# A change to a kernel

A Trainium2 kernel in Tile. Each change is traced through the code before it is run; then its result is given, and at the end why.

## The inputs

From the reference program:

~~~python
D_MODEL = 1024
BATCH = 1
SEQ = 256
DEPTH = 2
CTX_LEN = 256
GRID_W = 64
N_DIFF_HEADS = 4
DIFF_HEAD_DIM = 64
DIFF_V_DIM = 2 * DIFF_HEAD_DIM
DIFF_WIDTH = N_DIFF_HEADS * DIFF_V_DIM
ROPE_FREQS = DIFF_HEAD_DIM // 4
ROPE_THETA = 10000.0
Q_BLOCK = 128
POOL_WINDOWS = (2, 4, 8, 16)
N_POOL_GROUPS = len(POOL_WINDOWS)
POOL_GROUP_DIM = D_MODEL // 8
POOL_WIDTH = N_POOL_GROUPS * POOL_GROUP_DIM
MIX_WIDTH = DIFF_WIDTH + POOL_WIDTH
MIX_IN_WIDTH = 3 * DIFF_WIDTH + POOL_WIDTH
CONV_WIDTH = 31
CONV_CH = D_MODEL
D_FF = 2816
N_MOD = 9
N_EVEN = (DEPTH + 1) // 2
N_ODD = DEPTH // 2
ALPHA = (2.0 * DEPTH) ** 0.25
BETA = (8.0 * DEPTH) ** -0.25
FFN_HALF = 0.5
LN_EPS = 1e-5
kernel_name = 'hybrid_diffattn_pool_conformer_dit'
_first_inputs = setup_inputs
~~~

The reference program's inputs, by name, type and shape:

~~~text
x: float32 [1, 256, 1024]
c: float32 [1, 1024]
ctx: float32 [1, 256, 1024]
c_ctx: float32 [1024]
w_ada: float32 [2, 1024, 9216]
b_ada: float32 [2, 9216]
ln_g: float32 [2, 3, 1024]
ln_b: float32 [2, 3, 1024]
w_ffn_in: float32 [2, 2, 1024, 5632]
w_ffn_out: float32 [2, 2, 2816, 1024]
w_mix_in: float32 [1, 1024, 2048]
w_mix_out: float32 [1, 1024, 1024]
lam_q1: float32 [1, 64]
lam_k1: float32 [1, 64]
lam_q2: float32 [1, 64]
lam_k2: float32 [1, 64]
subln_g: float32 [1, 128]
w_pool: float32 [1, 4, 128, 128]
pool_scale: float32 [1, 512]
w_c1: float32 [1, 1024, 2048]
b_c1: float32 [1, 2048]
w_dw: float32 [1, 31, 1024]
b_dw: float32 [1, 1024]
conv_ln_g: float32 [1, 1024]
conv_ln_b: float32 [1, 1024]
w_c2: float32 [1, 1024, 1024]
b_c2: float32 [1, 1024]
~~~

## The kernel

This version passes the check below. Parts that the changes do not touch are left out, as marked.

~~~python
import math
from contextlib import ExitStack
import concourse.bass as bass
import concourse.tile as tile
from concourse import mybir
from concourse.masks import make_identity
from concourse._compat import with_exitstack
F32 = mybir.dt.float32
F32R = mybir.dt.float32r
AF = mybir.ActivationFunctionType
ALU = mybir.AluOpType
AX = mybir.AxisListType
PSUM = bass.MemoryType.PSUM
P = 128
D = 1024
KT = D // P
SEQ = 256
DFF = 2816
NFF = DFF // P
NH = 4
DEPTH = 2
EPS = 1e-5
ALPHA = (2.0 * DEPTH) ** 0.25
TAPS = 31
HALO = TAPS // 2
WINS = (2, 4, 8, 16)
HOLD = 5
HP = 700
NSEL = 24
NADA = 3
DVE_CONV = 5
SHARE = 18
CO = {}
_n = 0
for _name, _w in (("c", 8), ("cc", 8), ("lng", 48), ("lnb", 48), ("cvg", 8), ("cvb", 8), ("bc1", 16), ("bdw", 8),
                  ("psc", 4), ("sub", 1), ("bad", 16)):
    CO[_name] = _n
    _n += _w
NCOL = _n
@with_exitstack
def body(ctx: ExitStack, tc: tile.TileContext, out, a):
    nc = tc.nc
    act, dve, pool, pe = nc.scalar, nc.vector, nc.gpsimd, nc.tensor
    const = ctx.enter_context(tc.tile_pool(name="const", bufs=1))
    rawp = ctx.enter_context(tc.tile_pool(name="rawp", bufs=3))
    wp = ctx.enter_context(tc.tile_pool(name="wp", bufs=6))
    tp = ctx.enter_context(tc.tile_pool(name="tp", bufs=2))
    colp = ctx.enter_context(tc.tile_pool(name="colp", bufs=1))
    rowp = ctx.enter_context(tc.tile_pool(name="rowp", bufs=1))
    mmp = ctx.enter_context(tc.tile_pool(name="mmp", bufs=5, space=PSUM))
    trp = ctx.enter_context(tc.tile_pool(name="trp", bufs=2, space=PSUM))
    adp = ctx.enter_context(tc.tile_pool(name="adp", bufs=1, space=PSUM))
    def mmt(name):
        return mmp.tile([P, 512], F32, tag="mm", name=name)
    def trt(name):
        return trp.tile([P, 512], F32, tag="tr", name=name)
    cols = const.tile([P, NCOL], F32, name="cols")
    nc.sync.dma_start(cols, a["cols"])
    ident = const.tile([P, P], F32, name="ident")
    make_identity(nc, ident)
    ones = const.tile([P, P], F32R, name="ones")
    dve.memset(ones.bitcast(F32), 1.0)
    SEL = const.tile([P, NSEL + P], F32R, name="SEL")
    dve.memset(SEL.bitcast(F32), 0.0)
    dve.memset(SEL.bitcast(F32)[:, NSEL:NSEL + 1], 1.0)
    mhalf = const.tile([P, 4], F32, name="mhalf")
    dve.memset(mhalf, -0.5)
    binit = const.tile([P, 512], F32, name="binit")
    pool.memset(binit, 0.0)
    def col(name, i=0, n=1):
        return cols[:, CO[name] + i: CO[name] + i + n]
    sc = const.tile([P, 16], F32, name="sc")
    act.activation(sc, col("c", 0, 16), AF.Silu)
    XH = const.tile([P, KT, 512], F32R, name="XH")
    XL = const.tile([P, KT, 512], F32R, name="XL")
    h = [const.tile([P, D], F32, name=f"h{t}") for t in range(2)]
    jobs = []
    loaded = []
    ready = []
    taken = [0]
    def w_add(src, widths):
        jobs.append((src, widths))
    def pump_load(n):
        while len(loaded) < min(n, len(jobs)):
            i = len(loaded)
            src, widths = jobs[i]
            tot = sum(widths)
            r = rawp.tile([P, 2048], F32, tag="raw", name=f"raw{i}")
            dst = r[:, :tot]
            if len(src.shape) == 3:
                dst = dst.rearrange("p (q f) -> p q f", q=src.shape[1])
            nc.sync.dma_start(dst, src)
            loaded.append(r)
    qmap = []
    alt = {}
    def spare(pool, q0, n, tag, **kw):
        for q in range(q0, q0 + n):
            alt[q] = lambda name: pool.tile([P, 1024], F32R, tag=tag or name[:2] + "x", name=name, **kw)
    def pump_split(n):
        while len(ready) < min(n, len(qmap)):
            q = len(ready)
            ji, off, w = qmap[q]
            pump_load(ji + 1)
            r = loaded[ji]
            wh, wl = (alt[q](f"{x}{q}") if q in alt else wp.tile([P, 1024], F32R, tag=x, name=f"{x}{q}") for x in ("wh", "wl"))
            act.copy(wh[:, :w], r[:, off:off + w])
            dve.tensor_tensor(wl[:, :w], r[:, off:off + w], wh[:, :w].bitcast(F32), ALU.subtract)
            ready.append((wh, wl))
    def wnext(ahead=5):
        q = taken[0]
        taken[0] += 1
        pump_load(qmap[q][0] + 3)
        pump_split(q + ahead)
        return ready[q]
    def add_ffn(l, i, T, parts):
        for ks in parts:
            for ff in range(ks[0], ks[1], 2):
                if T == 2 and ff == 0:
                    for hh in range(2):
                        w_add(a["wfl"][2 * l + i - 1, :, hh * 2048:(hh + 1) * 2048], (1024, 1024))
                elif T == 4:
                    for j in range(2):
                        w_add(a["wfi"][l, i, ff + j].rearrange("u p f -> p u f"), (1024, 1024))
                else:
                    for u in range(2):
                        w_add(a["wfi"][l, i, ff:ff + 2, u].rearrange("j p f -> p j f"), (1024, 1024))
            for n in range(2):
                for k0 in range(ks[0], ks[1], 4):
                    nk = min(4, ks[1] - k0)
                    w_add(a["wfo"][l, i, n, :, k0 * 512:(k0 + nk) * 512], (1024,) * (nk // 2))
    PARTS4 = ((0, 8), (8, 16), (16, 22))
# ... lines 132 to 154 left out
    add_ffn(1, 1, 2, PARTS2)
    for ji, (_, widths) in enumerate(jobs):
        off = 0
        for w in widths:
            qmap.append((ji, off, w))
            off += w
    def mm3(ps, lh, ll, rh, rl, first, last):
        pe.matmul(ps, lh, rh, start=first, stop=False)
        pe.matmul(ps, lh, rl, start=False, stop=False)
        pe.matmul(ps, ll, rh, start=False, stop=last)
    def split(dh, dl, src):
        act.copy(dh, src)
        dve.tensor_tensor(dl, src, dh.bitcast(F32), ALU.subtract)
    mcol = {}
    mrow = {}
    bg = []
    cur_ada = [None]
    vid, vrow = {}, {}
    def ada_jobs(l, v, streams, gate=None):
        if gate is None:
            for s in streams:
                vid[l, v, s] = len(vid)
        for ch in range(2):
            st = {}
            def load(q, ch=ch, st=st):
                adap = cur_ada[0]
                st["raw", q] = adap.tile([P, 1024], F32, tag="adaraw", name=f"ada{l}{v}{ch}{q}", bufs=NADA)
                nc.sync.dma_start(st["raw", q], a["wada"][l, v, ch, q // 2, :, (q % 2) * 1024:(q % 2 + 1) * 1024])
            def unit(q, ch=ch, st=st):
                if q == 0:
                    o = v * D + ch * 512
                    nc.sync.dma_start(binit[0:1, :], a["b_ada"][l:l + 1, o:o + 512])
                    for s in streams:
                        st[s] = cur_ada[0].tile([P, 512], F32, tag="acc", name=f"acc{l}{v}{ch}{s}")
                for s in streams:
                    for k in range(2):
                        kk = q * 2 + k
                        src = binit if kk == 0 else st[s]
                        dve.scalar_tensor_tensor(st[s], st["raw", q][:, k * 512:(k + 1) * 512],
                                                 sc[:, s * 8 + kk: s * 8 + kk + 1], src, ALU.mult, ALU.add)
            def parts(ch=ch, st=st):
                adap = cur_ada[0]
                for s in streams:
                    ah = adap.tile([P, 512], F32R, tag="ah", bufs=1, name=f"ah{l}{v}{ch}{s}")
                    al = adap.tile([P, 512], F32R, tag="al", bufs=1, name=f"al{l}{v}{ch}{s}")
                    act.copy(ah, st[s])
                    pool.tensor_tensor(al, st[s], ah.bitcast(F32), ALU.subtract)
                    st["hl", s] = ah, al
            def fin(ch=ch, st=st, parts=parts):
                parts()
                for s in streams:
                    ah, al = st["hl", s]
                    if gate is not None:
                        if ch == 0:
                            mrow[l, v, s] = (rowp if v == 5 else cur_ada[0]).tile([P, D], F32, tag=f"grow{s}", name=f"grow{l}{v}{s}", bufs=1)
                        ps = trt(f"adps{l}{v}{ch}{s}")
                        pe.matmul(ps, ones, ah, start=True, stop=False)
                        pe.matmul(ps, ones, al, start=False, stop=True)
                        act.mul(mrow[l, v, s][:, ch * 512:(ch + 1) * 512], ps, gate)
                    else:
                        if not vrow:
                            vrow["ps"] = adp.tile([P, 512], F32, tag="ad", name="vrows")
                        r = 2 * vid[l, v, s] + ch
                        sel = SEL[:, NSEL - r:NSEL - r + P]
                        pe.matmul(vrow["ps"], sel, ah, start=r == 0, stop=False)
                        pe.matmul(vrow["ps"], sel, al, start=False, stop=r == NSEL - 1)
            for q in range(4):
                bg.append((lambda load=load, q=q: load(q), lambda unit=unit, q=q: unit(q), len(streams)))
            bg.append((None, fin, 0))
    def vec_cols():
        assert 2 * len(vid) == NSEL
        rows = cur_ada[0].tile([NSEL, 512], F32, tag="acc", name="vrow_sb")
        act.copy(rows, vrow["ps"][0:NSEL, :])
        tr = trt("vrow_tr")[:, 0:4 * NSEL]
        for j in range(4):
            pe.transpose(tr[:, j * NSEL:(j + 1) * NSEL], rows[:, j * P:(j + 1) * P], ident[0:NSEL, 0:NSEL])
        mc = colp.tile([P, NSEL // 2, 2, 4], F32, name="mc")
        dve.tensor_copy(mc, tr.rearrange("p (j v c) -> p v c j", j=4, c=2))
        for key, i in vid.items():
            mcol[key] = mc[:, i].rearrange("p c j -> p (c j)")
    rate = [0.0, 0.0]
    def bg_one():
        for pre, _, _ in bg[:NADA]:
            if pre is not None and id(pre) not in done:
                done[id(pre)] = pre
                pre()
        bg.pop(0)[1]()
    done = {}
    def pace(n):
        rate[0], rate[1] = sum(w for _, _, w in bg) / n, 0.0
    def bgstep():
        rate[1] += rate[0]
        while bg and rate[1] >= bg[0][2]:
            rate[1] -= bg[0][2]
            bg_one()
    bst = {}
    def ln_part(key, i, n, src):
        if key not in bst:
            bst[key] = tp.tile([P, n, 6], F32, tag="bst", name=f"bst{key}")
        dve.bn_stats(bst[key][:, i, :], src)
    def ln_scale(key):
        mv = tp.tile([P, 2], F32, tag="mv", name=f"mv{key}")
        dve.bn_aggr(mv, bst[key])
        rs = tp.tile([P, 1], F32, tag="rs", name=f"rs{key}")
        pool.tensor_scalar(rs, mv[:, 1:2], EPS, None, ALU.add)
        last_pow[0] = pool.tensor_tensor(rs, rs, mhalf[:, 0:1], ALU.pow)
        return mv, rs
    def ln_norm(t, key):
        mv, rs = ln_scale(key)
        for n in range(2):
            sl = slice(n * 512, (n + 1) * 512)
            dve.tensor_scalar(h[t][:, sl], h[t][:, sl], mv[:, 0:1], rs, ALU.subtract, ALU.mult)
    xmp = [None, 1]
    def to_x(src_of, tok0, A, B, func, name):
        xm = xmp[0].tile([P, KT, P], F32, tag="xm", bufs=xmp[1], name="xm" + name)
        for half in range(2):
            tr = trt(f"tr{name}{half}")
            for j in range(4):
                k = half * 4 + j
                pe.transpose(tr[:, j * P:(j + 1) * P], src_of[:, k * P:(k + 1) * P], ident)
            for j in range(4):
                k = half * 4 + j
                if func == AF.Identity and j % 2 == 0:
                    dve.tensor_scalar(xm[:, k, :], tr[:, j * P:(j + 1) * P], A[:, k:k + 1], B[:, k:k + 1], ALU.mult, ALU.add)
                else:
                    act.activation(xm[:, k, :], tr[:, j * P:(j + 1) * P], func, bias=B[:, k:k + 1], scale=A[:, k:k + 1])
            sl = slice(half * 4, half * 4 + 4)
            split(XH[:, sl, tok0:tok0 + P], XL[:, sl, tok0:tok0 + P], xm[:, sl, :])
    def mod_cols(l, v, s, ln):
        li, i = ln
        sh, scl = mcol[l, v, s], mcol[l, v + 1, s]
        A = colp.tile([P, 8], F32, name=f"mA{l}{v}{s}")
        B = colp.tile([P, 8], F32, name=f"mB{l}{v}{s}")
        o = (li * 3 + i) * 8
        pool.tensor_scalar(B, scl, 1.0, None, ALU.add)
        pool.tensor_tensor(A, B, col("lng", o, 8), ALU.mult)
        pool.tensor_tensor(B, B, col("lnb", o, 8), ALU.mult)
        pool.tensor_tensor(B, B, sh, ALU.add)
        return A, B
    later = []
    last_pow = [None]
    def affine(t, l, i, eng):
        for j, key in enumerate(("ln_g", "ln_b")):
            row = rowp.tile([P, D], F32, tag="lnrow", name=f"{key}{l}{i}{t}")
            pool.dma_start(row, a[key][l, i].partition_broadcast(P))
            for n in range(2):
                sl = slice(n * 512, (n + 1) * 512)
                eng.tensor_tensor(h[t][:, sl], h[t][:, sl], row[:, sl], (ALU.mult, ALU.add)[j])
    def flush(after=None):
        with tc.issue_after((after or last_pow[0]).ins):
            while later:
                later.pop(0)()
    def evac(ps, t, n, G, last, alpha, name, key=None):
        sl = slice(n * 512, (n + 1) * 512)
        tmp = tp.tile([P, 512], F32, tag="t2", bufs=3, name="ev" + name)
        dve.tensor_tensor(tmp, ps, G[:, sl], ALU.mult)
        if alpha != 1.0:
            dve.scalar_tensor_tensor(h[t][:, sl], h[t][:, sl], alpha, tmp, ALU.mult, ALU.add)
        else:
            (dve if last else pool).tensor_tensor(h[t][:, sl], h[t][:, sl], tmp, ALU.add)
        if key is not None:
            ln_part(key, n, 2, h[t][:, sl])
    def out_mm(ps, t, lh, ll, tok0, k, kk, w, first, last):
        wh, wl = w
        sl = slice(tok0 + t * P, tok0 + (t + 1) * P)
        ws = slice(kk * 512, (kk + 1) * 512)
        mm3(ps, lh[:, k, sl], ll[:, k, sl], wh[:, ws], wl[:, ws], first, last)
    def ffn(st, l, i, T, parts, gv, prep, finish, lead):
        nm = f"f{l}{i}"
        W = T * P
        gp = st.enter_context(tc.tile_pool(name="gp" + nm, bufs=1))
        xmp[:] = gp, 1
        nk = 8 if T == 4 else 16
        GH = gp.tile([P, nk, W], F32R, name="GH" + nm)
        GL = gp.tile([P, nk, W], F32R, name="GL" + nm)
        if T == 2 and (l, i) != (DEPTH - 1, 1):
            spare(gp, taken[0] + 66 - HOLD, 2, None, bufs=2)
        def gslice(q, n, sl):
            if q < nk:
                return GH[:, q:q + n, sl], GL[:, q:q + n, sl]
            sl = slice(SEQ + sl.start, SEQ + sl.stop)
            return XH[:, q - nk:q - nk + n, sl], XL[:, q - nk:q - nk + n, sl]
        def group(ps):
            wh, wl = wnext()
            for k in range(KT):
                mm3(ps, wh[:, k * P:(k + 1) * P], wl[:, k * P:(k + 1) * P], XH[:, k, 0:W], XL[:, k, 0:W],
                    k == 0, k == KT - 1)
            bgstep()
        def act_mul(gps, ups, g, n, name):
            sg = tp.tile([P, 512], F32, tag="t2", bufs=3, name="sg" + name)
            act.activation(sg, gps, AF.Silu)
            dve.tensor_tensor(sg, sg, ups, ALU.mult)
            split(*g, sg.rearrange("p (j w) -> p j w", j=n))
        for p0, p1 in parts:
            for ff in range(p0, p1, 2):
# ... lines 350 to 356 left out
                elif lead and ff == 0:
                    ws = [wnext() for _ in range(4)]
                    tr = None
                    for t in range(T):
# ... lines 361 to 363 left out
                        sg = tp.tile([P, 512], F32, tag="t2", bufs=3, name=f"lsg{nm}{t}")
# ... lines 365 to 404 left out
    with ExitStack() as st0:
        sp = st0.enter_context(tc.tile_pool(name="sp", bufs=1))
        xts = [sp.tile([P, KT, SEQ], F32, name=f"xt{s}") for s in range(2)]
        def load_x(ch):
            cs = slice(ch * 4, ch * 4 + 4)
            for s in range(2):
                nc.sync.dma_start(xts[s][:, cs, :], a["xT"][s].rearrange("p (k t) -> p k t", k=KT)[:, cs, :])
        c4 = sp.tile([P, 2, KT, 2], F32, name="c4")
        scv = sc.rearrange("p (s k) -> p s k", s=2)
        def first_mod(ch):
            for s in range(2):
                xt = xts[s]
                for k in range(ch * 4, ch * 4 + 4):
                    A, B = c4[:, 1, k, s:s + 1], c4[:, 0, k, s:s + 1]
                    if k % 2 == 0:
                        dve.tensor_scalar(xt[:, k, :], xt[:, k, :], A, B, ALU.mult, ALU.add)
                    else:
                        act.activation(xt[:, k, :], xt[:, k, :], AF.Identity, bias=B, scale=A)
                    if k % 2:
                        sl = slice(k - 1, k + 1)
                        split(XH[:, sl, s * SEQ:(s + 1) * SEQ], XL[:, sl, s * SEQ:(s + 1) * SEQ], xt[:, sl, :])
        for ch in range(2):
            cs = slice(ch * 4, ch * 4 + 4)
            for v in range(2):
                ps = mmt(f"st{v}{ch}")
                for hh in range(2):
                    aw = sp.tile([P, 2048], F32, tag="aw", name=f"aw{v}{ch}{hh}", bufs=3)
# ... lines 432 to 440 left out
                r2 = sp.tile([2, 512], F32, tag="r2", name=f"r2{v}{ch}", bufs=2)
# ... lines 442 to 453 left out
    AB = {}
    with ExitStack() as st1:
        hp = st1.enter_context(tc.tile_pool(name="hp", bufs=1))
        h += [hp.tile([P, D], F32, name=f"h{t}") for t in range(2, 4)]
        def load_rows(t):
            src = a["x"] if t < 2 else a["ctx"]
            nc.sync.dma_start(h[t], src[(t % 2) * P:(t % 2 + 1) * P, :])
        cur_ada[0] = st1.enter_context(tc.tile_pool(name="ada00", bufs=2))
# ... lines 462 to 471 left out
        def prep():
            vec_cols()
            AB[0, 1, 0] = mod_cols(0, 3, 0, (0, 0))
            AB[0, 1, 1] = mod_cols(0, 3, 1, (0, 0))
            AB[0, 2, 0] = mod_cols(0, 6, 0, (0, 1))
            AB[1, 0, 0] = mod_cols(1, 0, 0, (0, 2))
            AB[1, 1, 0] = mod_cols(1, 3, 0, (1, 0))
            AB[1, 2, 0] = mod_cols(1, 6, 0, (1, 1))
        def finish(t):
            ln_norm(t, f"f00{t}")
            A, B = AB[0, 1, t // 2]
            to_x(h[t], t * P, A, B, AF.Identity, f"a{t}")
            if t < 2:
                later.append(lambda: affine(t, 0, 0, pool))
# ... lines 486 to 488 left out
    with ExitStack() as st2:
        mp = st2.enter_context(tc.tile_pool(name="mp", bufs=1))
        m2 = st2.enter_context(tc.tile_pool(name="m2", bufs=2))
        xmp[:] = m2, 2
        cosT = mp.tile([P, SEQ], F32, name="cosT")
        nc.sync.dma_start(cosT, a["cosT"])
        sinT = mp.tile([P, SEQ], F32, name="sinT")
        nc.sync.dma_start(sinT, a["sinT"])
        perm = mp.tile([P, P], F32, name="perm")
        nc.sync.dma_start(perm, a["perm"])
        INV = m2.tile([P, 4, SEQ], F32, tag="pt", bufs=4, name="INV")
        nc.sync.dma_start(INV, a["inv"].partition_broadcast(P))
        lq = m2.tile([P, 4, 64], F32, tag="rh", name="lq")
        nc.sync.dma_start(lq, a["lam"].partition_broadcast(P))
        lam = mp.tile([P, 4], F32, name="lam")
# ... lines 504 to 509 left out
        subg = mp.tile([P, 1], F32, name="subg")
        dve.tensor_scalar(subg, col("sub"), 1.0 - lam_init, None, ALU.mult)
        def proj(ps, tok0, tok1):
            wh, wl = wnext()
            for k in range(KT):
                mm3(ps, wh[:, k * P:(k + 1) * P], wl[:, k * P:(k + 1) * P], XH[:, k, tok0:tok1], XL[:, k, tok0:tok1],
                    k == 0, k == KT - 1)
        UP = m2.tile([P, 4, 272], F32, tag="pt", bufs=4, name="UP")
        SA = m2.tile([P, 4, 272], F32, tag="pt", bufs=4, name="SA")
        SB = m2.tile([P, 4, 272], F32, tag="pt", bufs=4, name="SB")
# ... lines 520 to 528 left out
        PH = mp.tile([P, 4, SEQ], F32R, name="PH")
        PL = mp.tile([P, 4, SEQ], F32R, name="PL")
# ... lines 531 to 537 left out
        def rope(ps, dh, dl, scale, name):
            rh = m2.tile([P, SEQ], F32, tag="rh", name="rh" + name)
# ... lines 540 to 542 left out
            t1 = m2.tile([P, SEQ], F32, tag="rt1", bufs=1, name="rt1" + name)
            dve.tensor_tensor(t1, rh, cosT, ALU.mult)
            t2 = m2.tile([P, SEQ], F32, tag="rt2", bufs=1, name="rt2" + name)
            dve.tensor_tensor(t2, rot, sinT, ALU.mult)
            dve.tensor_tensor(t1, t1, t2, ALU.add)
            act.activation(dh, t1, AF.Copy, scale=scale)
            if scale == 1.0:
                dve.tensor_tensor(dl, t1, dh.bitcast(F32), ALU.subtract)
            else:
                dve.scalar_tensor_tensor(dl, t1, scale, dh.bitcast(F32), ALU.mult, ALU.subtract)
        Q, K, PT, R1 = {}, {}, {}, {}
        def do_q(hd):
            Q[hd] = [mp.tile([P, SEQ], F32R, name=f"{g}{hd}") for g in ("qh", "ql")]
            psq = mmt(f"q{hd}")[:, 0:SEQ]
            proj(psq, 0, SEQ)
            rope(psq, *Q[hd], 0.125, f"q{hd}")
        def do_k(hd):
            KH, KL = K[hd] = [m2.tile([P, 512], F32R, tag=g, name=f"{g}{hd}") for g in ("kh", "kl")]
            psk = mmt(f"k{hd}")
            proj(psk, 0, 2 * SEQ)
            rope(psk[:, 0:SEQ], KH[:, 0:SEQ], KL[:, 0:SEQ], 1.0, f"k{hd}")
            split(KH[:, SEQ:], KL[:, SEQ:], psk[:, SEQ:])
        VH = mp.tile([P, 4, 512], F32R, name="VH")
        VL = mp.tile([P, 4, 512], F32R, name="VL")
        def do_v():
            pss = [mmt(f"v{t}") for t in range(4)]
            for q in range(4):
                w = wnext()
                for t in range(4):
                    for kk in range(2):
                        k = q * 2 + kk
                        out_mm(pss[t], t, XH, XL, 0, k, kk, w, k == 0, k == KT - 1)
            for t in range(4):
                split(VH[:, t, :], VL[:, t, :], pss[t])
        def attend(hd):
            (QH, QL), (KH, KL) = Q[hd], K[hd]
            pth, ptl = PT[hd] = [m2.tile([P, 4, SEQ], F32R, tag="pt", bufs=4, name=f"{g}{hd}") for g in ("pth", "ptl")]
            r1 = R1[hd] = mp.tile([P, 2], F32, name=f"r1{hd}")
            for qt in range(2):
                nm = f"{hd}{qt}"
                qs = slice(qt * P, (qt + 1) * P)
                e = m2.tile([P, 2, 512], F32, tag="xm", name="e" + nm)
                mx = m2.tile([P, 2], F32, tag="mx", name="mx" + nm)
                sm = m2.tile([P, 2], F32, tag="sm", name="sm" + nm)
                for m in range(2):
                    ps = mmt(f"s{nm}{m}")
                    ds = slice(m * 64, (m + 1) * 64)
                    mm3(ps, QH[ds, qs], QL[ds, qs], KH[ds, :], KL[ds, :], True, True)
                    dve.tensor_reduce(mx[:, m:m + 1], ps, AX.X, ALU.max, negate=True)
                    act.activation(e[:, m, :], ps, AF.Exp, bias=mx[:, m:m + 1], accum_out=sm[:, m:m + 1])
                c2 = m2.tile([P, 1], F32, tag="c2", name="c2" + nm)
                dve.reciprocal(c2, sm[:, 1:2])
                dve.reciprocal(r1[:, qt:qt + 1], sm[:, 0:1])
                dve.scalar_tensor_tensor(c2, c2, sm[:, 0:1], lam[:, 2:3], ALU.mult, ALU.mult)
                dve.scalar_tensor_tensor(e[:, 0, :], e[:, 1, :], c2, e[:, 0, :], ALU.mult, ALU.add)
                tr = trt("ptr" + nm)
                for kt in range(4):
                    pe.transpose(tr[:, kt * P:(kt + 1) * P], e[:, 0, kt * P:(kt + 1) * P], ident)
                split(pth[:, :, qs], ptl[:, :, qs], tr.rearrange("p (k q) -> p k q", k=4))
        def attend_out(hd):
            pth, ptl = PT[hd]
            r1 = R1[hd]
            po = mmt(f"po{hd}")[:, 0:SEQ]
            hs = slice(hd * P, (hd + 1) * P)
            for kt in range(4):
                mm3(po, VH[:, kt, hs], VL[:, kt, hs], pth[:, kt, :], ptl[:, kt, :], kt == 0, kt == 3)
            oT = m2.tile([P, SEQ], F32, tag="oT", bufs=1, name=f"oT{hd}")
            act.copy(oT, po)
            tr = trt(f"otr{hd}")[:, 0:SEQ]
            ss = m2.tile([P, 2], F32, tag="ss", name=f"ss{hd}")
            on = m2.tile([P, 2, P], F32, tag="on", bufs=1, name=f"on{hd}")
            for qt in range(2):
                qs = slice(qt * P, (qt + 1) * P)
                pe.transpose(tr[:, qs], oT[:, qs], ident)
            for qt in range(2):
                act.activation(on[:, qt, :], tr[:, qt * P:(qt + 1) * P], AF.Square, scale=r1[:, qt:qt + 1],
                               accum_out=ss[:, qt:qt + 1])
            pool.tensor_scalar(ss, ss, 1.0 / P, EPS, ALU.mult, ALU.add)
            pool.tensor_tensor(ss, ss, mhalf[:, 0:2], ALU.pow)
            for qt in range(2):
                dve.tensor_scalar(on[:, qt, :], tr[:, qt * P:(qt + 1) * P], ss[:, qt:qt + 1], r1[:, qt:qt + 1],
                                  ALU.mult, ALU.mult)
            tb = trt(f"otb{hd}")[:, 0:SEQ]
            for qt in range(2):
                pe.transpose(tb[:, qt * P:(qt + 1) * P], on[:, qt, :], ident)
            y = m2.tile([P, SEQ], F32, tag="y", name=f"y{hd}")
            act.activation(y, tb, AF.Copy, scale=subg)
            split(XH[:, hd, SEQ:2 * SEQ], XL[:, hd, SEQ:2 * SEQ], y)
        for hd in range(NH):
# ... lines 632 to 640 left out
        attend(2)
        wh, wl = wnext()
        for g in range(4):
            pg = mmt(f"pg{g}")[:, 0:SEQ]
            gs = slice(g * P, (g + 1) * P)
            mm3(pg, wh[:, gs], wl[:, gs], PH[:, g, :], PL[:, g, :], True, True)
            y = m2.tile([P, SEQ], F32, tag="y", name=f"yp{g}")
            act.activation(y, pg, AF.Copy, scale=col("psc", g))
            split(XH[:, 4 + g, SEQ:2 * SEQ], XL[:, 4 + g, SEQ:2 * SEQ], y)
        attend_out(1)
        attend(3)
        attend_out(2)
        attend_out(3)
        flush(pooled)
        spare(m2, taken[0] + 4, 2, "pt", bufs=4)
        pss = {(n, t): mmt(f"mo{n}{t}") for n in range(2) for t in range(2)}
        for kk0 in (4, 0):
            ws = [wnext() for _ in range(4)]
            for t in range(2):
                for n in range(2):
                    for q in range(2):
                        for kk in range(2):
                            k = kk0 + q * 2 + kk
                            out_mm(pss[n, t], t, XH, XL, SEQ, k, kk, ws[2 * n + q], k == 4, k == 3)
                    if kk0 == 0:
                        with tc.high_priority(HP):
                            evac(pss[n, t], t, n, mrow[0, 5, 0], True, ALPHA, f"m{n}{t}", f"m0{t}")
                if kk0 == 0:
                    with tc.high_priority(HP):
                        ln_norm(t, f"m0{t}")
                        A, B = AB[0, 2, 0]
                        to_x(h[t], t * P, A, B, AF.Identity, f"b{t}")
                    later.append(lambda t=t: affine(t, 0, 1, pool))
    def sub_ffn(l, i, gates, ln, nxt):
        with ExitStack() as st:
            cur_ada[0] = st.enter_context(tc.tile_pool(name=f"ada{l}{i}", bufs=2))
            for (gl, gv, f) in gates:
                ada_jobs(gl, gv, (0,), gate=f)
            if nxt is None:
                lnr = [cur_ada[0].tile([P, D], F32, name=f"lnr{j}", bufs=1) for j in range(2)]
                for j, key in enumerate(("ln_g", "ln_b")):
                    nc.sync.dma_start(lnr[j], a[key][ln].partition_broadcast(P))
            def finish(t):
                if nxt is not None:
                    ln_norm(t, f"f{l}{i}{t}")
                    A, B = AB[nxt]
                    to_x(h[t], t * P, A, B, AF.Identity, f"{l}{i}{t}")
                    later.append(lambda: affine(t, *ln, pool))
                else:
                    mv, rs = ln_scale(f"f{l}{i}{t}")
                    for n in range(2):
                        sl = slice(n * 512, (n + 1) * 512)
                        dve.scalar_tensor_tensor(h[t][:, sl], h[t][:, sl], mv[:, 0:1], lnr[0][:, sl], ALU.subtract, ALU.mult)
                    for n in range(2):
                        sl = slice(n * 512, (n + 1) * 512)
                        dve.scalar_tensor_tensor(h[t][:, sl], h[t][:, sl], rs, lnr[1][:, sl], ALU.mult, ALU.add)
                        nc.sync.dma_start(out[0, t * P:(t + 1) * P, sl], h[t][:, sl])
            pace(56)
            ffn(st, l, i, 2, PARTS2, lambda t: (l, 2 if i == 0 else 8, 0), lambda: None, finish, True)
    sub_ffn(0, 1, [(0, 8, 0.5)], (0, 2), (1, 0, 0))
    sub_ffn(1, 0, [(1, 2, 0.5), (1, 5, 1.0)], (1, 0), (1, 1, 0))
    with ExitStack() as st3:
        cp = st3.enter_context(tc.tile_pool(name="cp", bufs=1))
        c2 = st3.enter_context(tc.tile_pool(name="c2", bufs=2))
        xmp[:] = c2, 2
        bcr = cp.tile([P, D], F32, name="bcr")
        nc.sync.dma_start(bcr, a["b_c2"][0].partition_broadcast(P))
        G = mrow[1, 5, 0]
        pool.tensor_tensor(bcr, bcr, G, ALU.mult)
        pool.tensor_scalar(bcr, bcr, 1.0 / ALPHA, None, ALU.mult)
        wd = cp.tile([P, 8 * TAPS], F32, name="wd")
        nc.sync.dma_start(wd, a["wdw"])
        warm = cp.tile([P, 1], F32, name="warm")
        zp = cp.tile([P, KT, SEQ + 2 * HALO], F32, name="zp")
        pool.memset(zp, 0.0)
        cv = cp.tile([P, KT, SEQ], F32, name="cv")
        taps = []
        sgi = [None]
        def glu(j, aps, gps, t0=0, n=SEQ):
            sg = tp.tile([P, 512], F32, tag="t2", bufs=3, name=f"csg{j}{t0}")
            sgi[0] = act.activation(sg[:, 0:n], gps, AF.Sigmoid, bias=col("bc1", 8 + j))
            dve.scalar_tensor_tensor(zp[:, j, HALO + t0:HALO + t0 + n], aps, col("bc1", j), sg[:, 0:n], ALU.add, ALU.mult)
        def dve_tap(j, tap):
            o = j * TAPS + tap
            if tap == 0:
                dve.tensor_scalar(cv[:, j, :], zp[:, j, 0:SEQ], wd[:, o:o + 1], col("bdw", j), ALU.mult, ALU.add)
            else:
                dve.scalar_tensor_tensor(cv[:, j, :], zp[:, j, tap:tap + SEQ], wd[:, o:o + 1], cv[:, j, :], ALU.mult, ALU.add)
        def tapstep(n):
            for _ in range(n):
                if taps:
                    dve_tap(*taps.pop(0))
        cvt = {}
        def back(j):
            half = j // 4
            for t in range(2):
                if (t, half) not in cvt:
                    cvt[t, half] = mmt(f"cvt{t}{half}")
                pe.transpose(cvt[t, half][:, (j % 4) * P:(j % 4 + 1) * P], cv[:, j, t * P:(t + 1) * P], ident)
                if j == 3:
                    ln_part(f"c{t}", 0, 5, cvt[t, 0])
                elif j > 3:
                    ln_part(f"c{t}", j - 3, 5, cvt[t, 1][:, (j % 4) * P:(j % 4 + 1) * P])
        ws = [wnext() for _ in range(4)]
        for t in range(2):
            ps = mmt(f"cl{t}")
            for k in range(KT):
                out_mm(ps, t, XH, XL, 0, k, k % 2, ws[k // 2], k == 0, k == KT - 1)
            ag = tp.tile([P, 512], F32, tag="t2", bufs=3, name=f"ag{t}")
            act.copy(ag, ps)
            tr = trt(f"cltr{t}")
            for j in range(4):
                pe.transpose(tr[:, j * P:(j + 1) * P], ag[:, j * P:(j + 1) * P], ident)
            for j in range(2):
                glu(j, tr[:, j * P:(j + 1) * P], tr[:, (2 + j) * P:(3 + j) * P], t * P, P)
        taps += [(j, tap) for j in range(2) for tap in range(TAPS)]
        for j in range(2, 8):
            ps = mmt(f"c1{j}")
            for u in range(2):
                wh, wl = wnext()
                for k in range(KT):
                    mm3(ps[:, u * SEQ:(u + 1) * SEQ], wh[:, k * P:(k + 1) * P], wl[:, k * P:(k + 1) * P],
                        XH[:, k, 0:SEQ], XL[:, k, 0:SEQ], k == 0, k == KT - 1)
                tapstep(4)
            glu(j, ps[:, 0:SEQ], ps[:, SEQ:])
            if j < DVE_CONV:
                taps += [(j, tap) for tap in range(SHARE if j == DVE_CONV - 1 else TAPS)]
        with tc.issue_after(sgi[0].ins):
            act.activation(warm, mhalf[:, 0:1], AF.Silu)
        flush()
        for t in range(2):
            later.append(lambda t=t: pool.tensor_tensor(h[t], h[t], bcr, ALU.add))
        flush()
        tapstep(len(taps))
        for j in range(3):
            back(j)
        pcs = {}
        for j in [DVE_CONV - 1] + list(range(DVE_CONV, 8)):
            pc = trt(f"pc{j}")[:, 0:SEQ]
            t0 = SHARE if j < DVE_CONV else 0
            for tap in range(t0, TAPS):
                dg = c2.tile([P, P], F32, tag="dg", name=f"dg{j}{tap}", bufs=8)
                o = j * TAPS + tap
                act.activation(dg, ident, AF.Copy, scale=wd[:, o:o + 1])
                pe.matmul(pc, dg, zp[:, j, tap:tap + SEQ], start=tap == t0, stop=tap == TAPS - 1)
            if j < DVE_CONV:
                part = c2.tile([P, SEQ], F32, name="part", bufs=1)
                act.copy(part, pc)
            else:
                act.activation(cv[:, j, :], pc, AF.Identity, bias=col("bdw", j))
                if j < 7:
                    back(j)
        back(3)
        back(7)
        dve.tensor_tensor(cv[:, DVE_CONV - 1, :], cv[:, DVE_CONV - 1, :], part, ALU.add)
        back(DVE_CONV - 1)
        rb = mmt("rb")
        for t in range(2):
            mv, rs = ln_scale(f"c{t}")
            mr = c2.tile([P, 1], F32, tag="mr", name=f"mr{t}")
            dve.tensor_scalar(mr, mv[:, 0:1], rs, -1.0, ALU.mult, ALU.mult)
            for i, v in enumerate((rs, mr)):
                dgr = c2.tile([P, P], F32, tag="dgr", name=f"dgr{t}{i}")
                dve.tensor_scalar(dgr, ident, v, None, ALU.mult)
                pe.matmul(rb[:, i * SEQ + t * P:i * SEQ + (t + 1) * P], ones.bitcast(F32), dgr, start=True, stop=True)
        for j in range(8):
            dve.tensor_tensor(cv[:, j, :], cv[:, j, :], rb[:, 0:SEQ], ALU.mult)
            dve.tensor_tensor(cv[:, j, :], cv[:, j, :], rb[:, SEQ:], ALU.add)
            act.activation(cv[:, j, :], cv[:, j, :], AF.Silu, bias=col("cvb", j), scale=col("cvg", j))
            if j % 2:
                sl = slice(j - 1, j + 1)
                split(XH[:, sl, SEQ:2 * SEQ], XL[:, sl, SEQ:2 * SEQ], cv[:, sl, :])
        spare(c2, taken[0] + 4, 4, None, bufs=4)
        for n in range(2):
            pss = [mmt(f"c2{n}{t}") for t in range(2)]
            ws = [wnext() for _ in range(4)]
            for t, k in [(t, 2 * q + kk) for q in range(4) for t in range(2) for kk in range(2)] if n == 0 else \
                    [(t, k) for t in range(2) for k in range(KT)]:
                out_mm(pss[t], t, XH, XL, SEQ, k, k % 2, ws[k // 2], k == 0, k == KT - 1)
                if k < KT - 1:
                    continue
                with tc.high_priority(HP):
                    evac(pss[t], t, n, G, True, ALPHA, f"c2{n}{t}", f"d{t}")
                    if n == 1:
                        ln_norm(t, f"d{t}")
                        A, B = AB[1, 2, 0]
                        to_x(h[t], t * P, A, B, AF.Identity, f"d{t}")
                if n == 1:
                    later.append(lambda t=t: affine(t, 1, 1, pool))
    sub_ffn(1, 1, [(1, 8, 0.5)], (1, 2), None)
def _layout(i):
    import numpy as np
    f = lambda v: np.asarray(v)
    ar = np.ascontiguousarray
    L = DEPTH
    o = {}
    def vec(v):
        return f(v).reshape(-1, P).T
    b_ada = f(i["b_ada"])
    o["cols"] = ar(np.concatenate([
        vec(i["c"]), vec(i["c_ctx"]), vec(i["ln_g"]), vec(i["ln_b"]), vec(i["conv_ln_g"]), vec(i["conv_ln_b"]),
        vec(i["b_c1"]), vec(i["b_dw"]), vec(i["pool_scale"]), vec(i["subln_g"]), vec(b_ada[0, :2 * D])], axis=1))
    o["wdw"] = ar(f(i["w_dw"])[0].reshape(TAPS, 8, P).transpose(2, 1, 0).reshape(P, 8 * TAPS))
    x, ctx = f(i["x"])[0], f(i["ctx"])[0]
    o["x"], o["ctx"] = ar(x), ar(ctx)
    o["xT"] = ar(np.stack([v.reshape(SEQ, KT, P).transpose(2, 1, 0).reshape(P, KT * SEQ) for v in (x, ctx)]))
    o["wada"] = ar(f(i["w_ada"]).reshape(L, 2, 4, P, 9, 2, 512).transpose(0, 4, 5, 1, 3, 2, 6).reshape(L, 9, 2, 2, P, 2048))
    o["b_ada"] = ar(b_ada)
    o["ln_g"], o["ln_b"] = ar(f(i["ln_g"])), ar(f(i["ln_b"]))
    o["wfi"] = ar(f(i["w_ffn_in"]).reshape(L, 2, KT, P, 2, NFF, P).transpose(0, 1, 5, 4, 3, 2, 6).reshape(L, 2, NFF, 2, P, 1024))
    wl = f(i["w_ffn_in"]).reshape(4, KT, P, 2, NFF, P)[1:, :, :, :, 0:2]
    o["wfl"] = ar(wl.transpose(0, 2, 1, 3, 4, 5).reshape(3, P, KT * 512))
    o["wfo"] = ar(f(i["w_ffn_out"]).reshape(L, 2, NFF, P, 2, 512).transpose(0, 1, 4, 3, 2, 5).reshape(L, 2, 2, P, NFF * 512))
    wm = f(i["w_mix_in"])[0]
# ... lines 855 to 857 left out
    o["wpool"] = ar(f(i["w_pool"])[0].transpose(1, 0, 2).reshape(P, 512))
    for nm, key in (("wmo", "w_mix_out"), ("wc2", "w_c2")):
        o[nm] = ar(f(i[key])[0].reshape(KT, P, 2, 512).transpose(2, 1, 0, 3).reshape(2, P, KT * 512))
    o["wcl"] = ar(f(i["w_c1"])[0].reshape(KT, P, 2, KT * P)[:, :, :, 0:2 * P].transpose(1, 0, 2, 3).reshape(P, KT * 512))
    c1 = f(i["w_c1"])[0].reshape(KT, P, 2, 8, P).transpose(3, 2, 1, 0, 4).reshape(8, 2, P, 1024)
# ... lines 863 to 867 left out
    inv = (f4(10000.0) ** (-np.arange(16, dtype=f4) / f4(16))).astype(f4)
    ang = np.stack([(pos // 64).astype(f4)[:, None] * inv, (pos % 64).astype(f4)[:, None] * inv], 1)
    tab = lambda v: ar(np.broadcast_to(v.astype(f4).transpose(1, 2, 0)[None, :, None], (2, 2, 2, 16, SEQ)).reshape(P, SEQ))
    o["cosT"], o["sinT"] = tab(np.cos(ang)), tab(np.sin(ang))
    perm = np.zeros((P, P), f4)
    for m in range(P):
        if m % 32 < 16:
            perm[m + 16, m] = -1.0
        else:
            perm[m - 16, m] = 1.0
    o["perm"] = perm
    cnt = np.stack([np.clip(pos - w // 2 + w, 0, SEQ) - np.clip(pos - w // 2, 0, SEQ) for w in WINS])
    o["inv"] = (1.0 / cnt).astype(f4)
    return o
def kernel(**inputs):
    import concourse.bacc as _bacc
# ... lines 884 to 886 left out
    for name, v in _layout(inputs).items():
        arrays[f"in_{name}"] = v
        args[name] = nc.dram_tensor(f"in_{name}", v.shape, mybir.dt.from_np(v.dtype), kind="ExternalInput").ap()
    out = nc.dram_tensor("out_0_dram", (1, SEQ, D), F32, kind="ExternalOutput").ap()
    with tile.TileContext(nc) as tc:
        body(tc, out, args)
    r = _run(nc, [arrays], core_ids=[0])
    return r.results[0]["out_0_dram"]
~~~

## The check

Each version is built for the chip and then run in the instruction-level simulator with its race detector on. The run must end, and the outputs must be finite and agree with the reference within bounds. A version can fail by a data race, a semaphore race, a deadlock, NaN or inf, wrong values, a read of memory that it has not written, or a refusal by the build. The simulator fills memory that was never written with NaN and refuses most reads of bytes that still belong to an earlier tile. Tile gives a tile its slot at its first write; tiles of one tag take their slots in the order in which the code first writes them, while other ready work may be reordered; a deadlock over slots is found when the kernel is built.

## Change 1, to the kernel above

~~~diff
--- before.py
+++ after.py
@@ -28,8 +28,10 @@
 HP = 700
 NSEL = 24
 NADA = 3
-DVE_CONV = 5
-SHARE = 18
+DVE_CONV = (0, 2, 4)
+POOL_CONV = (1, 3)
+PE_CONV = (5, 6, 7)
+SHARE = 16
 CO = {}
 _n = 0
 for _name, _w in (("c", 8), ("cc", 8), ("lng", 48), ("lnb", 48), ("cvg", 8), ("cvb", 8), ("bc1", 16), ("bdw", 8),
@@ -685,7 +687,8 @@
                     ln_norm(t, f"f{l}{i}{t}")
                     A, B = AB[nxt]
                     to_x(h[t], t * P, A, B, AF.Identity, f"{l}{i}{t}")
-                    later.append(lambda: affine(t, *ln, pool))
+                    if ln != (1, 0):
+                        later.append(lambda: affine(t, *ln, pool))
                 else:
                     mv, rs = ln_scale(f"f{l}{i}{t}")
                     for n in range(2):
@@ -705,9 +708,13 @@
         xmp[:] = c2, 2
         bcr = cp.tile([P, D], F32, name="bcr")
         nc.sync.dma_start(bcr, a["b_c2"][0].partition_broadcast(P))
+        lnr = [cp.tile([P, D], F32, name=f"clnr{j}") for j in range(2)]
+        for j, key in enumerate(("ln_g", "ln_b")):
+            nc.sync.dma_start(lnr[j], a[key][1, 0].partition_broadcast(P))
         G = mrow[1, 5, 0]
         pool.tensor_tensor(bcr, bcr, G, ALU.mult)
-        pool.tensor_scalar(bcr, bcr, 1.0 / ALPHA, None, ALU.mult)
+        act.mul(bcr, bcr, 1.0 / ALPHA)
+        pool.tensor_tensor(lnr[1], lnr[1], bcr, ALU.add)
         wd = cp.tile([P, 8 * TAPS], F32, name="wd")
         nc.sync.dma_start(wd, a["wdw"])
         warm = cp.tile([P, 1], F32, name="warm")
@@ -720,16 +727,38 @@
             sg = tp.tile([P, 512], F32, tag="t2", bufs=3, name=f"csg{j}{t0}")
             sgi[0] = act.activation(sg[:, 0:n], gps, AF.Sigmoid, bias=col("bc1", 8 + j))
             dve.scalar_tensor_tensor(zp[:, j, HALO + t0:HALO + t0 + n], aps, col("bc1", j), sg[:, 0:n], ALU.add, ALU.mult)
+        accs = {}
+        pds = []
         def dve_tap(j, tap):
-            o = j * TAPS + tap
+            w = wd[:, j * TAPS + tap:j * TAPS + tap + 1]
             if tap == 0:
-                dve.tensor_scalar(cv[:, j, :], zp[:, j, 0:SEQ], wd[:, o:o + 1], col("bdw", j), ALU.mult, ALU.add)
+                i = DVE_CONV.index(j)
+                if i % 2 == 0:
+                    accs[j] = adp.tile([P, 512], F32, tag="ad", name="acc01") if i == 0 else mmt(f"acc{j}")
+                else:
+                    accs[j] = accs[DVE_CONV[i - 1]][:, SEQ:]
+            acc = accs[j][:, 0:SEQ]
+            if tap == 0:
+                dve.tensor_scalar(acc, zp[:, j, 0:SEQ], w, col("bdw", j), ALU.mult, ALU.add)
             else:
-                dve.scalar_tensor_tensor(cv[:, j, :], zp[:, j, tap:tap + SEQ], wd[:, o:o + 1], cv[:, j, :], ALU.mult, ALU.add)
-        def tapstep(n):
-            for _ in range(n):
-                if taps:
-                    dve_tap(*taps.pop(0))
+                dve.scalar_tensor_tensor(acc, zp[:, j, tap:tap + SEQ], w, acc, ALU.mult, ALU.add)
+            if tap == TAPS - 1:
+                act.copy(cv[:, j, :], acc)
+        def pool_tap(j, tap):
+            w = wd[:, j * TAPS + tap:j * TAPS + tap + 1]
+            if tap == 0:
+                act.activation(cv[:, j, :], zp[:, j, 0:SEQ], AF.Identity, bias=col("bdw", j), scale=w)
+            else:
+                if tap % 4 == 1:
+                    pds.append(c2.tile([P, 4, SEQ], F32, tag=("whx", "wlx")[len(pds) % 2], name=f"pd{j}{tap}", bufs=4))
+                pd = pds[-1][:, (tap - 1) % 4, :]
+                act.activation(pd, zp[:, j, tap:tap + SEQ], AF.Copy, scale=w)
+                pool.tensor_tensor(cv[:, j, :], cv[:, j, :], pd, ALU.add)
+        ptaps = []
+        def tapstep(n, m):
+            for fn, todo, k in ((dve_tap, taps, n), (pool_tap, ptaps, m)):
+                for _ in range(min(k, len(todo))):
+                    fn(*todo.pop(0))
         cvt = {}
         def back(j):
             half = j // 4
@@ -737,7 +766,7 @@
                 if (t, half) not in cvt:
                     cvt[t, half] = mmt(f"cvt{t}{half}")
                 pe.transpose(cvt[t, half][:, (j % 4) * P:(j % 4 + 1) * P], cv[:, j, t * P:(t + 1) * P], ident)
-                if j == 3:
+                if j == 2:
                     ln_part(f"c{t}", 0, 5, cvt[t, 0])
                 elif j > 3:
                     ln_part(f"c{t}", j - 3, 5, cvt[t, 1][:, (j % 4) * P:(j % 4 + 1) * P])
@@ -753,7 +782,13 @@
                 pe.transpose(tr[:, j * P:(j + 1) * P], ag[:, j * P:(j + 1) * P], ident)
             for j in range(2):
                 glu(j, tr[:, j * P:(j + 1) * P], tr[:, (2 + j) * P:(3 + j) * P], t * P, P)
-        taps += [(j, tap) for j in range(2) for tap in range(TAPS)]
+        def add_taps(j):
+            if j in DVE_CONV:
+                taps.extend((j, tap) for tap in range(TAPS))
+            elif j in POOL_CONV or j == PE_CONV[0]:
+                ptaps.extend((j, tap) for tap in range(SHARE if j == PE_CONV[0] else TAPS))
+        for j in range(2):
+            add_taps(j)
         for j in range(2, 8):
             ps = mmt(f"c1{j}")
             for u in range(2):
@@ -761,48 +796,49 @@
                 for k in range(KT):
                     mm3(ps[:, u * SEQ:(u + 1) * SEQ], wh[:, k * P:(k + 1) * P], wl[:, k * P:(k + 1) * P],
                         XH[:, k, 0:SEQ], XL[:, k, 0:SEQ], k == 0, k == KT - 1)
-                tapstep(4)
+                tapstep(4, 4)
             glu(j, ps[:, 0:SEQ], ps[:, SEQ:])
-            if j < DVE_CONV:
-                taps += [(j, tap) for tap in range(SHARE if j == DVE_CONV - 1 else TAPS)]
+            add_taps(j)
         with tc.issue_after(sgi[0].ins):
             act.activation(warm, mhalf[:, 0:1], AF.Silu)
-        flush()
-        for t in range(2):
-            later.append(lambda t=t: pool.tensor_tensor(h[t], h[t], bcr, ALU.add))
-        flush()
-        tapstep(len(taps))
-        for j in range(3):
-            back(j)
-        pcs = {}
-        for j in [DVE_CONV - 1] + list(range(DVE_CONV, 8)):
+        tapstep(len(taps), len(ptaps))
+        last = None
+        for j, nxt in zip(PE_CONV, ((0, 1), (5, 2, 3), (6, 4, 7))):
             pc = trt(f"pc{j}")[:, 0:SEQ]
-            t0 = SHARE if j < DVE_CONV else 0
+            t0 = SHARE if j == PE_CONV[0] else 0
             for tap in range(t0, TAPS):
                 dg = c2.tile([P, P], F32, tag="dg", name=f"dg{j}{tap}", bufs=8)
                 o = j * TAPS + tap
                 act.activation(dg, ident, AF.Copy, scale=wd[:, o:o + 1])
-                pe.matmul(pc, dg, zp[:, j, tap:tap + SEQ], start=tap == t0, stop=tap == TAPS - 1)
-            if j < DVE_CONV:
+                last = pe.matmul(pc, dg, zp[:, j, tap:tap + SEQ], start=tap == t0, stop=tap == TAPS - 1)
+            if t0:
                 part = c2.tile([P, SEQ], F32, name="part", bufs=1)
                 act.copy(part, pc)
+                parts = lambda: pool.tensor_tensor(cv[:, PE_CONV[0], :], cv[:, PE_CONV[0], :], part, ALU.add)
             else:
                 act.activation(cv[:, j, :], pc, AF.Identity, bias=col("bdw", j))
-                if j < 7:
-                    back(j)
-        back(3)
-        back(7)
-        dve.tensor_tensor(cv[:, DVE_CONV - 1, :], cv[:, DVE_CONV - 1, :], part, ALU.add)
-        back(DVE_CONV - 1)
+            if j == PE_CONV[1]:
+                parts()
+            with tc.issue_after(last.ins):
+                for b in nxt:
+                    back(b)
+        mv = c2.tile([P, 2, 2], F32, name="cmv", bufs=1)
+        rm = c2.tile([P, 2, 2], F32, name="crm", bufs=1)
+        for t in range(2):
+            dve.bn_aggr(mv[:, t, :], bst[f"c{t}"])
+        pool.tensor_scalar(rm[:, 0, :], mv[:, :, 1], EPS, None, ALU.add)
+        last_pow[0] = pool.tensor_tensor(rm[:, 0, :], rm[:, 0, :], mhalf[:, 0:2], ALU.pow)
+        dve.scalar_tensor_tensor(rm[:, 1, :], mv[:, :, 0], -1.0, rm[:, 0, :], ALU.mult, ALU.mult)
         rb = mmt("rb")
-        for t in range(2):
-            mv, rs = ln_scale(f"c{t}")
-            mr = c2.tile([P, 1], F32, tag="mr", name=f"mr{t}")
-            dve.tensor_scalar(mr, mv[:, 0:1], rs, -1.0, ALU.mult, ALU.mult)
-            for i, v in enumerate((rs, mr)):
-                dgr = c2.tile([P, P], F32, tag="dgr", name=f"dgr{t}{i}")
-                dve.tensor_scalar(dgr, ident, v, None, ALU.mult)
+        for i in range(2):
+            for t in range(2):
+                dgr = c2.tile([P, P], F32, tag="dg", name=f"dgr{i}{t}", bufs=8)
+                dve.tensor_scalar(dgr, ident, rm[:, i, t:t + 1], None, ALU.mult)
                 pe.matmul(rb[:, i * SEQ + t * P:i * SEQ + (t + 1) * P], ones.bitcast(F32), dgr, start=True, stop=True)
+        with tc.issue_after(last_pow[0].ins):
+            for t in range(2):
+                pool.tensor_tensor(h[t], h[t], lnr[0], ALU.mult)
+                pool.tensor_tensor(h[t], h[t], lnr[1], ALU.add)
         for j in range(8):
             dve.tensor_tensor(cv[:, j, :], cv[:, j, :], rb[:, 0:SEQ], ALU.mult)
             dve.tensor_tensor(cv[:, j, :], cv[:, j, :], rb[:, SEQ:], ALU.add)
~~~

### Trace

1. The diff, hunk by hunk.
   - Constants: `DVE_CONV`, `POOL_CONV` and `PE_CONV` become tuples, and `SHARE` becomes 16.
   - `finish` of `sub_ffn`: no `affine` is queued when `ln == (1, 0)`.
   - Conv setup: two `lnr` rows in `cp`, 4096 B each. `bcr` is scaled by ScalarE, and `lnr[1]` takes `bcr`.
   - Taps: DVE accumulators go to PSUM (tag "ad", then tag "mm"). `pool_tap` uses products in c2 tags "whx"/"wlx". `tapstep` takes two counts.
   - `back`: the first statistics call moves from `j == 3` to `j == 2`.
   - `add_taps` distributes the taps, and `tapstep(4, 4)` runs in the loop.
   - Tail: new PE loop with `nxt` tuples, new `cmv`/`crm`, `dgr` moved to tag "dg", and `h` scaled on GpSimd after the pow.

2. Constants against uses. Channels 0, 2, 4 go to DVE, 1 and 3 to GpSimd, and 5, 6, 7 to PE, which covers all eight. Channel 5 has taps 0..15 in `ptaps` and 16..30 on PE (`t0 = SHARE`), 31 in total. `part` is joined by `parts()` at `j == PE_CONV[1]`, before `back(5)` is written. The only bias of channel 5 comes at tap 0 in `pool_tap`. The split is consistent.

3. The removed affine. Before, h became h·g + b and then gained `bcr`, which is b_c2·G/ALPHA. Now `lnr[1]` holds b + bcr, and `pool.tensor_tensor(h[t], h[t], lnr[0], ALU.mult)` followed by the add gives the same h. `evac` reads h later in the code, so the dependency holds despite `high_priority`. Both rows are loaded by DMA before `lnr[1], lnr[1], bcr`. The removed `flush()` has nothing from (1, 0) left to run. The value is preserved.

4. SBUF space, in bytes per partition, as far as printed.
   - const: cols 704, ident 512, ones 512, SEL 608, mhalf 32, binit 2048, sc 64, XH and XL 32768, h 8192, making 45440.
   - rawp 24576, wp 49152, tp about 6528, colp about 768, rowp 8192. Running total 134656.
   - cp: bcr 4096, lnr 8192, wd 992, warm 32, zp 9152, cv 8192, making 30656. Running total 165312.
   - c2: xm 8192, whx 16384, wlx 16384, dg 4096, part 1024, cmv and crm 64, making 46144. Total 211456.
   The Trainium skill's SBUF page gives about 208 KiB usable. About 1,400 B remain, so the sum fits, narrowly, on the printed tiles.

5. DVE accumulators. i = 0 (j = 0) takes the single "ad" slot. The earlier `vrows` was last read by `act.copy(rows, vrow["ps"][0:NSEL, :])`, long before. i = 1 (j = 2) takes `accs[0][:, SEQ:]`, 256 columns. i = 2 (j = 4) takes an "mm" tile. Is the instruction legal? `scalar_tensor_tensor(acc, zp..., w, acc)` has one PSUM tensor input, one SBUF tensor input and an fp32 PSUM output, and the skill's PSUM page allows at most one tensor input from PSUM. The ScalarE copy of channel 0 and the DVE writes of channel 2 share a bank, but Tile serializes two engines on one bank within a tensor. Legal and ordered.

6. GpSimd products. Taps 1, 5, ..., 29 each open a `pd` tile of 4·256 fp32 = 4096 B, and tap 30 uses index 1 of the tile from tap 29. Every slice is written by `act.activation(pd, ...)` immediately before its read. All operands are in SBUF, so GpSimd never touches PSUM. The later `spare(c2, ...)` weights share the tags with the same size and `bufs=4`, and the products have no later reader. Closed.

7. The "mm" slots. The loop runs 12 calls of `tapstep(4, 4)`, consuming 48 DVE taps: 31 of channel 0 and 17 of channel 2. `acc4` therefore opens in the final `tapstep(len(taps), len(ptaps))`, after all `c1` tiles. Then `cvt00`, `cvt10`, `cvt01`, `cvt11` make five with `acc4`. `rb` is the sixth, and its slot frees when `acc4` is copied out or a `cvt` has had its last access. No cycle appears.

8. Who writes the columns that the moved statistics call reads? In `back`, each t does a transpose into `cvt[t, half][:, (j % 4) * P:(j % 4 + 1) * P]`, and then
   `if j == 2: ln_part(f"c{t}", 0, 5, cvt[t, 0])`,
   which is `bn_stats` over all 512 columns. The write order is `((0, 1), (5, 2, 3), (6, 4, 7))`.
   - After PE channel 5: `back(0)` opens `cvt00` and `cvt10` and writes columns 0..127; `back(1)` writes 128..255.
   - After PE channel 6: `back(5)` writes columns 128..255 of `cvt01`/`cvt11` and reads only them. `back(2)` writes 256..383 of `cvt00`, then reads 0..511 of it, and does the same for `cvt10`.
   - Only then does `back(3)` write columns 384..511.
   So the read covers 128 columns that nothing has written under this tile.

9. Could something else supply them? Tile keeps the program's order between accesses that overlap: the transpose of channel 3, traced after the `bn_stats`, becomes a write after a read and cannot move ahead. `issue_after` only delays PE instructions. No memset covers `cvt`. The "mm" slot's columns 384..511 last belonged to an earlier "mm" tile, so these bytes are stale ones. The suspicion holds. For comparison, the old `j == 3` test with `back(3)` after 0, 1, 2 read only written columns.

10. Remaining places. The upper half reads one 128-column slice per channel at indices 1..4, all written just before. `cmv` is filled by the two `bn_aggr` calls, `rm[:, 0, :]` by GpSimd, and `rm[:, 1, :]` by DVE before `dgr`. `rm[:, i, t:t + 1]` lies in SBUF as a per-partition scalar. `last_pow[0]` is set before its `issue_after`. Nothing here fails.

11. Weighing. The build sees ordinary dependencies and space that fits, so no earlier stop shows. The read in step 8 is certain on every schedule: `bn_stats` of `cvt[0, 0]` takes columns 384..511 before channel 3 is transposed. The simulator refuses this read of bytes still belonging to an earlier tile, so it stops there before any wrong statistic could reach the output. The forecast is a read of unwritten or foreign memory.

Verdict before the run: it reads memory that it has not written, or goes out of bounds (chance of passing: 3 in 100).

### Result

The version read memory that it had not written, or went out of bounds.

~~~text
RuntimeError: Attempt to read data for psum tensor cvt00_9160 (id: 248) accessed memory that's potentially conflicting with
  - c14_8644 (line 56, id: 242)
~~~

## Trying a fix

Step 8 found it: `cvt00_9160` is its `cvt00`, and `c14_8644` (line 56, id 242) the earlier "mm" tile still owning columns 384..511. A repair can transpose channel 3 before channel 2's `bn_stats`; reordering `nxt` keeps the moved call and mends `cvt10` too.

~~~diff
--- before.py
+++ after.py
@@ -804,5 +804,5 @@
         tapstep(len(taps), len(ptaps))
         last = None
-        for j, nxt in zip(PE_CONV, ((0, 1), (5, 2, 3), (6, 4, 7))):
+        for j, nxt in zip(PE_CONV, ((0, 1), (5, 3, 2), (6, 4, 7))):
             pc = trt(f"pc{j}")[:, 0:SEQ]
             t0 = SHARE if j == PE_CONV[0] else 0
~~~

With 0, 1, 5, 3, 2 all four column blocks of `cvt00` and `cvt10` are written before `bn_stats` reads 512 columns. Channel 3's taps precede channel 5's in `ptaps`, so the earlier transpose adds no circular wait. Space and slot counts stay the same. What remains is the narrow SBUF total, which the build accepted, and a later fault that the stop may have hidden in the new tail. Chance of passing: 88 in 100.

The patched version passed the check.

The run confirms that transposing channel 3 before channel 2's statistics cures the read; the patched version was not run on a chip. The patch keeps the moved call and gives up nothing of the change but the order of `back(2)` and `back(3)`. The test `j == 2` still holds good only while 2 comes last of channels 0 to 3 in the `nxt` tuples; no other printed `back` order needs mending. The reorder is not the only repair: with the tuple `(5, 2, 3)` kept, the test `j == 3` would also read after all four transposes.

## Why change 1 failed

The rule is the check's: most reads of bytes that still belong to an earlier tile are refused, and this `bn_stats` read is one of them. Before the change `j == 3` ran the statistics after all four transposes. On a chip, by the Trainium skill's PSUM page, nothing resets PSUM data within a process, so `bn_stats` would take a stale gate projection (for `cvt00`, that of channel 4) in place of channel 3's values, and mean and variance would be wrong (not run).

The trace in hindsight. Steps 8 and 9 decided it and hold: one lists the columns that each `back` call writes before the 512-column read, the other rules out any other writer. The message settles which "mm" tile step 9 left unnamed. The pass of the patched version bears out that the narrow margin of step 4 draws no refusal, and that the places which step 10 cleared raise no fault in the check. The deciding steps needed none of the left-out lines; the sum in step 4 holds only for the printed tiles, as it says.

To carry over. When a change moves a read of a tile that is filled by slices, or reorders the calls that fill it, list the slices that the read covers and see that each is written before it in the new call order.
